# QKV projection of a float32 batch, stacked into q, k, v

A Trainium2 kernel in Tile, and a series of changes to it. Each change is traced through the code, then its result is given.

The kernel multiplies 8192 rows of `x`, taken as 32 pairs of 128-row tiles, by the 768 x 2304 weight, split into four 512-column blocks and a 256-column remainder. Pairs 0 and 1 are cast to bf16, turned by TensorE with `eye` into PSUM and copied into `xb[0]` and `xb[1]`; later pairs are turned by VectorE into `xf[p]`, then rounded to `xb[p]` and summed into `sr[p]`. The first pairs use plain bf16 products in `block`; pairs from 2 on use a seven-product scheme on half-size blocks, accumulated in PSUM and combined by ScalarE and VectorE. Weights and inputs arrive mainly on `nc.sync`, and results leave mainly from `o_pool` and `or_pool` tiles. Tile derives the semaphores from the order in which the code reads and writes each tile, and a pool's `bufs` limits how many tiles of a tag are live.

## The reference

~~~python
import numpy as np
def setup_inputs():
    batch, seq, hidden = 16, 512, 768
    return {
        "x": np.random.randn(batch, seq, hidden).astype(np.float32),
        "w_qkv": np.random.randn(hidden, 3 * hidden).astype(np.float32),
    }
def reference(x: np.ndarray, w_qkv: np.ndarray) -> np.ndarray:
    qkv = np.matmul(x, w_qkv)
    hidden = x.shape[-1]
    q = qkv[..., :hidden]
    k = qkv[..., hidden:2*hidden]
    v = qkv[..., 2*hidden:]
    return np.stack([q, k, v], axis=0).astype(np.float32)
import numpy as _np_drawn
_drawn = setup_inputs
def setup_inputs():
    _np_drawn.random.seed(16434884)
    return _drawn()
~~~

## The kernel

This version passes the check below.

~~~python
from contextlib import ExitStack
import concourse.bass as bass
import concourse.tile as tile
from concourse import mybir
from concourse.masks import make_identity
from concourse._compat import with_exitstack
@with_exitstack
def kernel_body(
    ctx: ExitStack,
    tc: tile.TileContext,
    x: bass.AP,
    w_qkv: bass.AP,
    out: bass.AP,
):
    nc = tc.nc
    P = 128
    G = 32
    B, T, H = x.shape
    M = B * T
    K = H
    N3 = w_qkv.shape[1]
    KT = K // P
    KH = KT // 2
    KC = K // 4
    NP = M // (2 * P)
    CB = 512
    REM = N3 - 4 * CB
    Q_OFF = (0, 2 * CB + REM)
    R_OFF = 2 * CB
    fp32 = mybir.dt.float32
    f32r = mybir.dt.float32r
    bf16 = mybir.dt.bfloat16
    ident = mybir.ActivationFunctionType.Identity
    add = mybir.AluOpType.add
    sub = mybir.AluOpType.subtract
    x_flat = x.rearrange("b t h -> (b t) h")
    out_flat = out.rearrange("s b t h -> s (b t) h")
    ctx.enter_context(tc.manual_schedule())
    w_pool = ctx.enter_context(tc.tile_pool(name="w", bufs=1))
    tq_pool = ctx.enter_context(tc.tile_pool(name="tq", bufs=2))
    bt_pool = ctx.enter_context(tc.tile_pool(name="bt", bufs=1))
    o_pool = ctx.enter_context(tc.tile_pool(name="o", bufs=5))
    st_pool = ctx.enter_context(tc.tile_pool(name="st", bufs=3))
    or_pool = ctx.enter_context(tc.tile_pool(name="or", bufs=2))
    xin_pool = ctx.enter_context(tc.tile_pool(name="xin", bufs=3))
    xf_pool = ctx.enter_context(tc.tile_pool(name="xf", bufs=2))
    xb_pool = ctx.enter_context(tc.tile_pool(name="xb", bufs=4))
    rem_pool = ctx.enter_context(tc.tile_pool(name="rem", bufs=1))
    s_pool = ctx.enter_context(tc.tile_pool(name="s", bufs=2))
    ps_pool = ctx.enter_context(tc.tile_pool(name="ps", bufs=8, space=bass.MemoryType.PSUM))
    tiny = w_pool.tile([P, 1], fp32, name="tiny")
    eye = w_pool.tile([P, 176], bf16, name="eye")[:, :P]
    w_rem = [w_pool.tile([P, KH, REM], bf16, name="w_rem0"), None]
    b1 = [w_pool.tile([P, KT, CB], bf16, name=f"b1_{q}") for q in range(2)]
    b22 = [w_pool.tile([P, KH, CB], f32r, name=f"b22_{q}") for q in range(2)]
    t_0 = w_pool.tile([P, 4, KH, CB], f32r, name="t_0")
    w_rem[1] = rem_pool.tile([P, KH, REM], bf16, name="w_rem1")
    ts = [[t_0[:, n] for n in range(4)], None]
    both = bt_pool.tile([P, 2, KH * CB], fp32, name="both", tag="both")
    st_first = both[:, 0].rearrange("p (j n) -> p j n", j=KH)
    bt = both[:, 1].bitcast(bf16).rearrange("p (j n) -> p j n", j=KT)
    def load_w(dst, j0, nj, off, cols):
        rows = w_qkv.rearrange("(p j) n -> p j n", j=KT)
        nc.sync.dma_start(dst, rows[:, j0:j0 + nj, off:off + cols])
    stage = {}
    def load_blocks(q, c, nj=KH):
        if q == 0:
            t = tq_pool.tile([P, KT, CB], fp32, name="st0", tag="tq")
            for j in range(0, KT, nj):
                load_w(t[:, j:j + nj], j, nj, Q_OFF[q] + c * CB, CB)
            stage[q, 0, c], stage[q, 1, c] = t[:, :KH, :], t[:, KH:, :]
        else:
            for h in range(2):
                if c == 0 and h == 0:
                    t = st_first
                else:
                    t = st_pool.tile([P, KH, CB], fp32, name="st1", tag="st")[:]
                load_w(t, h * KH, KH, Q_OFF[q] + c * CB, CB)
                stage[q, h, c] = t
    def sum_w(q, n):
        t1, t2, t3, t4 = ts[q]
        o, in0, in1 = {
            1: (t1, stage[q, 0, 1], stage[q, 0, 0]),
            2: (t2, stage[q, 1, 1], t1),
            3: (t3, stage[q, 1, 1], stage[q, 0, 1]),
            4: (t4, stage[q, 1, 0], t2),
        }[n]
        nc.vector.tensor_tensor(o, in0, in1, op=sub)
    xin, xf, xb, sr = {}, {}, {}, {}
    def load_x_half(p, h, eng):
        rows = x_flat[p * 2 * P:(p + 1) * 2 * P, :].rearrange("(g b) k -> b g k", b=G)
        for i in (2 * h, 2 * h + 1):
            eng.dma_start(xin[p][i * G:(i + 1) * G], rows[:, :, i * KC:(i + 1) * KC])
    def load_x_rows(p, parts=range(8)):
        if p not in xin:
            xin[p] = xin_pool.tile([P, 2 * P // G, KC], fp32, name="xin")
        rows = x_flat[p * 2 * P:(p + 1) * 2 * P, :].rearrange("(g b) k -> b g k", b=G)
        for n in parts:
            r, i = divmod(n, 4)
            gs = slice(r * P // G, (r + 1) * P // G)
            nc.sync.dma_start(
                xin[p][i * G:(i + 1) * G, gs], rows[:, gs, i * KC:(i + 1) * KC]
            )
    def load_x(p, other):
        xin[p] = xin_pool.tile([P, 2 * P // G, KC], fp32, name="xin")
        load_x_half(p, 0, nc.sync)
        if other is not None:
            load_x_half(p, 1, other)
    def transpose(p, cuts=(0, 8)):
        if p not in xf:
            xf[p] = xf_pool.tile([P, KT, 2 * P], fp32, name="xf")
        turned = xf[p][:].rearrange("p j (g b) -> p g j b", b=G)
        rows = xin[p][:].rearrange("p g (a j) -> p g j a", a=G)
        for g, end in zip(cuts, cuts[1:]):
            nc.vector.transpose(turned[:, g:end], rows[:, g:end])
    def load_rows(p):
        xin[p] = xin_pool.tile([P, 2, K], fp32, name="xin")
        rows = x_flat[p * 2 * P:(p + 1) * 2 * P, :]
        nc.sync.dma_start(xin[p][:], rows.rearrange("(r m) k -> m r k", m=P))
    xc, turned_rows = {}, {}
    def shared_cast(dst, src, n):
        nc.vector.tensor_copy(out=dst[:, :n], in_=src[:, :n])
        nc.scalar.activation(dst[:, n:], src[:, n:], ident)
    def cast_row(p, r, n):
        if p not in xc:
            xc[p] = s_pool.tile([P, 2, K], bf16, name="xc", tag="s")
        shared_cast(xc[p][:, r], xin[p][:, r], n)
    def turn_row(p, r):
        if r == 0:
            xb[p] = xb_pool.tile([P, KT, 2 * P], bf16, name="xb", tag="xb")
        cols = xc[p][:, r, :].rearrange("m (p j) -> m j p", j=KT)
        ps = ps_pool.tile([P, KT, P], bf16, name="ps")
        for j in range(KT):
            nc.tensor.transpose(ps[:, j, :], cols[:, j, :], eye)
        turned_rows[p, r] = ps
    def copy_row(p, r, h, eng):
        n = slice(h * KH, (h + 1) * KH)
        dst, src = xb[p][:, n, r * P:(r + 1) * P], turned_rows[p, r][:, n, :]
        if eng is nc.scalar:
            eng.activation(dst, src, ident)
        else:
            eng.tensor_copy(out=dst, in_=src)
    def round_x(p):
        xb[p] = xb_pool.tile([P, KT, 2 * P], bf16, name="xb", tag="xb")
        nc.gpsimd.tensor_copy(out=xb[p][:], in_=xf[p][:])
    act, dve = nc.scalar, nc.vector
    def round_rows(p, lo, hi, eng):
        n = slice(lo, hi)
        if lo == 0:
            xb[p] = xb_pool.tile([P, KT, 2 * P], bf16, name="xb", tag="xb")
        if eng is act:
            eng.activation(xb[p][:, :, n], xf[p][:, :, n], ident)
        else:
            eng.tensor_copy(out=xb[p][:, :, n], in_=xf[p][:, :, n])
    def sums_x(p, eng=None):
        t = xf[p]
        a11, a12 = t[:, :KH, :P], t[:, KH:, :P]
        a21, a22 = t[:, :KH, P:], t[:, KH:, P:]
        s = s_pool.tile([P, 5, KH, P], f32r, name="s")
        sr[p] = s
        sums = {
            1: lambda g: g.tensor_tensor(s[:, 1], a21, a22, op=add),
            2: lambda g: g.tensor_tensor(s[:, 2], s[:, 1], a11, op=sub),
            3: lambda g: g.tensor_tensor(s[:, 3], a11, a21, op=sub),
            0: lambda g: g.tensor_copy(out=s[:, 0], in_=a22),
            4: lambda g: g.tensor_tensor(s[:, 4], a12, s[:, 2], op=sub),
        }
        if eng is not None:
            return sums
        for n in (1, 2, 3, 0, 4):
            sums[n](nc.gpsimd)
    class Quad:
        pass
    def quad(p, q, pool=o_pool, tag="o"):
        u = Quad()
        u.p, u.q = p, q
        u.o = pool.tile([P, 2, 2 * CB], fp32, name="o", tag=tag)
        u.x = u.y = u.z = None
        return u
    def product(u, n, ps, start):
        t1, t2, t3, t4 = ts[u.q]
        if n <= 2:
            h = (n - 1) * KH
            lhs = [xb[u.p][:, h + j, :P] for j in range(KH)]
            rhs = [b1[u.q][:, h + j, :] for j in range(KH)]
        else:
            k, t = {3: (4, b22[u.q][:]), 4: (0, t4), 5: (1, t1), 6: (2, t2), 7: (3, t3)}[n]
            lhs = [sr[u.p][:, k, j, :] for j in range(KH)]
            rhs = [t[:, j, :] for j in range(KH)]
        for j in range(KH):
            nc.tensor.matmul(
                ps[:], lhs[j], rhs[j],
                start=(start and j == 0), stop=(j == KH - 1), skip_group_check=True,
            )
    def bank():
        return ps_pool.tile([P, CB], fp32, name="ps")
    def evacuate(u):
        nc.scalar.activation(u.o[:, 0, :CB], u.x[:], ident)
    def do(u, n, out=True):
        c11, c12 = u.o[:, 0, :CB], u.o[:, 0, CB:]
        c21, c22 = u.o[:, 1, :CB], u.o[:, 1, CB:]
        if n == 1:
            u.x = bank()
            product(u, 1, u.x, True)
            if out:
                evacuate(u)
        elif n == 2:
            u.z = bank()
            product(u, 2, u.z, True)
            nc.vector.tensor_tensor(c11, c11, u.z[:], op=add)
        elif n == 6:
            first = u.x is None
            if first:
                u.x = bank()
            product(u, 6, u.x, first)
            nc.scalar.activation(c12, u.x[:], ident)
        elif n == 5:
            u.y = bank()
            product(u, 5, u.y, True)
            if u.p == NP - 1:
                nc.scalar.activation(c22, u.y[:], ident)
        elif n == 7:
            product(u, 7, u.x, False)
            if u.p == NP - 1:
                nc.vector.tensor_tensor(c22, c22, u.x[:], op=add)
            else:
                nc.scalar.activation(c22, u.x[:], ident)
                nc.vector.tensor_tensor(c22, c22, u.y[:], op=add)
        elif n == 4:
            product(u, 4, u.x, False)
            nc.scalar.activation(c21, u.x[:], ident)
        elif n == 3:
            product(u, 3, u.y, False)
            nc.vector.tensor_tensor(c12, c12, u.y[:], op=add)
    def rows_of(s, p, lo, hi):
        return out_flat[s, p * 2 * P:(p + 1) * 2 * P, lo:hi].rearrange("(r m) n -> m r n", m=P)
    def store_quad(u):
        if u.q == 0:
            nc.sync.dma_start(rows_of(0, u.p, 0, H), u.o[:, :, :H])
            nc.sync.dma_start(rows_of(1, u.p, 0, 2 * CB - H), u.o[:, :, H:])
        else:
            part = 2 * H - Q_OFF[1]
            nc.sync.dma_start(rows_of(1, u.p, H - part, H), u.o[:, :, :part])
            nc.sync.dma_start(rows_of(2, u.p, 0, H), u.o[:, :, part:])
    def rem_row(p, r, ps):
        for j in range(KT):
            nc.tensor.matmul(
                ps, xb[p][:, j, r * P:(r + 1) * P], w_rem[j // KH][:, j % KH, :],
                start=(j == 0), stop=(j == KT - 1), skip_group_check=True,
            )
    def rem(p, eng=nc.sync, between=None):
        ps = ps_pool.tile([P, 2, REM], fp32, name="ps")
        rem_row(p, 0, ps[:, 0, :])
        if between is not None:
            between()
        rem_row(p, 1, ps[:, 1, :])
        def copied():
            o = or_pool.tile([P, 2, REM], fp32, name="orem")
            act.activation(o[:], ps[:], ident)
            return lambda: eng.dma_start(rows_of(1, p, R_OFF - H, R_OFF - H + REM), o[:])
        return copied
    def two(a, b, early, u=None):
        do(a, 1)
        do(b, 1, u is None)
        if u is None:
            early()
            rem(a.p)()()
        else:
            middle(u)
            copied = rem(a.p, between=lambda: third(u))
            evacuate(b)
            early()
            copied()()
            fourth(u)
            load_x(a.p + 3, nc.sync)
        do(a, 2)
        do(b, 2)
        summed(a, b)
    def summed(a, b, between={}, store=True):
        parts = {7: (1, CB, 2 * CB), 4: (1, 0, CB), 3: (0, CB, 2 * CB)}
        for i, (u, n) in enumerate(
            ((a, 6), (b, 6), (a, 5), (a, 7), (b, 5), (b, 7), (a, 4), (a, 3), (b, 4), (b, 3))
        ):
            do(u, n)
            if store == "parts" and n in parts:
                store_cols(u, *parts[n], nc.sync)
            elif n == 3 and store:
                store_quad(u)
            between.get(i, lambda: None)()
    def add_first(u):
        c12, c21, c22 = u.o[:, 0, CB:], u.o[:, 1, :CB], u.o[:, 1, CB:]
        u.z = bank()
        product(u, 1, u.z, True)
        for c in (c22, c12, c21):
            dve.tensor_tensor(c, c, u.z[:], op=add)
    def add_second(u):
        product(u, 2, u.z, False)
        act.activation(u.o[:, 0, :CB], u.z[:], ident)
        store_quad(u)
    def plain(a, b, c, d, early, rem_c, stored=False):
        add_first(a)
        add_first(b)
        rem(a.p)()()
        do(c, 1)
        do(d, 1)
        early()
        rem_c()
        do(c, 2)
        do(d, 2)
        add_second(a)
        add_second(b)
        if stored:
            for u in (c, d):
                store_cols(u, 0, 0, CB, nc.sync)
    def store_cols(u, r, lo, hi, eng):
        c = Q_OFF[u.q] + lo
        n = hi - lo
        row = (2 * u.p + r) * P
        src = u.o[:, r, lo:hi]
        left = (c // H + 1) * H - c
        if left >= n:
            dst = out_flat[c // H, row:row + P, c % H:c % H + n]
        else:
            assert 2 * left == n
            first = out_flat[c // H, row:row + P, c % H:H]
            dst = bass.AP(first.tensor, first.offset, [[H, P], [M * H - H + left, 2], [1, left]])
            src = src.rearrange("m (s n) -> m s n", s=2)
        eng.dma_start(dst, src)
    def rem_stored(p, r):
        ps = bank()
        rem_row(p, r, ps[:, :REM])
        o = or_pool.tile([P, 2, REM], fp32, name="orem")
        half = REM // 2
        nc.scalar.activation(o[:, 0, :half], ps[:, :half], ident)
        nc.vector.tensor_copy(out=o[:, 0, half:], in_=ps[:, half:REM])
        row = (2 * p + r) * P
        nc.scalar.dma_start(out_flat[1, row:row + P, R_OFF - H:R_OFF - H + REM], o[:, 0, :])
    def last(a, b):
        do(a, 1)
        do(b, 1)
        rem_stored(a.p, 0)
        for u in (a, b):
            do(u, 2)
            store_cols(u, 0, 0, CB, nc.sync)
        do(a, 6)
        do(b, 6)
        for u in (a, b):
            do(u, 5)
            do(u, 7)
            store_cols(u, 1, CB, 2 * CB, nc.sync)
        for u in (a, b):
            do(u, 4)
            store_cols(u, 1, 0, CB, nc.scalar if u is a else nc.sync)
            do(u, 3)
            store_cols(u, 0, CB, 2 * CB, nc.sync)
        rem_stored(a.p, 1)
    ND = 2
    zero = xb_pool.tile([P, CB], bf16, name="zero", tag="xb")
    nc.vector.memset(zero[:], 0.0)
    load_rows(0)
    nc.scalar.activation(tiny[:], zero[:, :1], ident)
    make_identity(nc, eye)
    load_rows(1)
    load_blocks(0, 0, 1)
    load_blocks(0, 1)
    st_rem = o_pool.tile([P, KT, REM], fp32, name="str", tag="o")
    load_w(st_rem[:], 0, KT, R_OFF, REM)
    load_x_rows(2)
    load_blocks(1, 0)
    def busy(n):
        ps = bank()
        for _ in range(n):
            nc.tensor.matmul(ps[:], zero[:, :P], zero[:], start=True, stop=True)
    def cast_j(q, c, w, j, eng=act):
        src = stage[q, j // KH, c][:, j % KH, :]
        if eng is act:
            eng.activation(w[:, j, :], src, ident)
        else:
            eng.tensor_copy(out=w[:, j, :], in_=src)
    quads = {}
    def block(q, c, w, groups, between={}):
        ps = {}
        late = []
        def finish(n):
            p, r = divmod(n, 2)
            u = quads[p, q]
            act.activation(u.o[:, r, c * CB:(c + 1) * CB], ps[n][:], ident)
        for i, (js, tiles) in enumerate(groups):
            for n in tiles:
                p, r = divmod(n, 2)
                if n not in ps:
                    ps[n] = bank()
                for j in js:
                    nc.tensor.matmul(
                        ps[n][:], xb[p][:, j, r * P:(r + 1) * P], w[:, j, :],
                        start=(j == 0), stop=(j == KT - 1), skip_group_check=True,
                    )
                if KT - 1 not in js:
                    continue
                if (p, q) not in quads:
                    quads[p, q] = quad(p, q)
                late.append(lambda n=n: finish(n))
            between.get(i, lambda: None)()
        return late
    def halves(tiles):
        return [(range(h * KH, (h + 1) * KH), tiles) for h in range(2)]
    def middle(u):
        do(u, 6)
        do(u, 5)
        act.activation(u.o[:, 1, CB:], u.y[:], ident)
    def third(u):
        c22 = u.o[:, 1, CB:]
        product(u, 7, u.x, False)
        dve.tensor_tensor(c22, c22, u.x[:], op=add)
        do(u, 3)
    def fourth(u):
        do(u, 4)
        store_quad(u)
    def ahead(p, reversed_pair):
        transpose(p)
        if reversed_pair:
            sums_x(p)
            round_x(p)
        else:
            round_x(p)
            sums_x(p)
    singles = [((0, ), (0, 1)), ((0, ), (2, 3))]
    singles += [((j, ), range(4)) for j in range(1, KT)]
    busy(10)
    for r in range(2):
        cast_row(0, r, K // 2)
    for r in range(2):
        turn_row(0, r)
    copy_row(0, 0, 0, dve)
    busy(2)
    for r in range(2):
        cast_row(1, r, 480)
    for r in range(2):
        turn_row(1, r)
    shared_cast(b1[0][:, 0], stage[0, 0, 0][:, 0, :], 288)
    copy_row(0, 1, 0, dve)
    copy_row(1, 0, 0, act)
    copy_row(1, 1, 0, dve)
    shared_cast(b1[0][:, 1], stage[0, 0, 0][:, 1, :], 320)
    for p, r in ((0, 0), (0, 1), (1, 0), (1, 1)):
        copy_row(p, r, 1, act)
    for j in range(2, KT):
        cast_j(0, 0, b1[0], j, dve)
    late0 = block(0, 0, b1[0], singles)
    cast_j(0, 1, bt, 0, dve)
    cast_j(0, 1, bt, 1, act)
    cast_j(0, 1, bt, 2, dve)
    sum_w(0, 1)
    late0[0]()
    cast_j(0, 1, bt, 3, act)
    cast_j(0, 1, bt, 4, dve)
    cast_j(0, 1, bt, 5, act)
    sum_w(0, 2)
    for f in late0[1:]:
        f()
    dve.tensor_copy(out=w_rem[0][:], in_=st_rem[:, :KH])
    nc.gpsimd.tensor_copy(out=w_rem[1][:], in_=st_rem[:, KH:])
    nc.gpsimd.tensor_copy(out=b22[0][:], in_=stage[0, 1, 1])
    late = block(0, 1, bt, [((j, ), range(4)) for j in range(KT)])
    rems = [rem(p) for p in range(2)]
    transpose(2, (0, 2, 4, 8))
    late[0]()
    late[1]()
    round_rows(2, 0, P // 2, act)
    round_rows(2, P // 2, P, act)
    rem_stores = [rems[0]()]
    late[2]()
    round_rows(2, P, 2 * P, act)
    sums = sums_x(2, dve)
    sums[0](nc.gpsimd)
    sums[1](dve)
    sums[2](dve)
    sum_w(0, 3)
    sums[3](dve)
    sums[4](dve)
    u = quad(2, 0)
    do(u, 1)
    late[3]()
    rem_stores.append(rems[1]())
    load_blocks(1, 1)
    for store in rem_stores:
        store()
    load_x_rows(3)
    for p in range(2):
        store_quad(quads[p, 0])
    load_x(4, nc.sync)
    do(u, 2)
    cast_j(1, 0, b1[1], 0)
    rem2 = rem(2)
    middle(u)
    cast_j(1, 0, b1[1], 1)
    store2 = []
    def rest():
        sum_w(0, 4)
        third(u)
        for j in range(2, KT):
            cast_j(1, 0, b1[1], j)
        for j in range(KH):
            cast_j(1, 1, bt, j)
        store2.append(rem2())
    def end():
        fourth(u)
        store2[0]()
        for j in range(KH, KT):
            cast_j(1, 1, bt, j)
    slices = [((j, ), range(4)) for j in range(KT)]
    late = block(1, 0, b1[1], slices, {0: rest, 3: end})
    t_1 = [tq_pool.tile([P, 2, KH, CB], f32r, name=f"t_1{n}", tag="tq") for n in range(2)]
    ts[1] = [t_1[n // 2][:, n % 2] for n in range(4)]
    for f in late:
        f()
    sum_w(1, 1)
    sum_w(1, 2)
    nc.gpsimd.tensor_copy(out=b22[1][:], in_=stage[1, 1, 1])
    transpose(3, (0, 4, 8))
    round_rows(3, 0, P, act)
    round_rows(3, P, 2 * P, nc.gpsimd)
    sums_x(3)
    sum_w(1, 3)
    sum_w(1, 4)
    for f in block(1, 1, bt, halves(range(4))):
        f()
    for p in range(2):
        store_quad(quads[p, 1])
    u2 = quad(2, 1, bt_pool, "both")
    do(u2, 1)
    do(u2, 2)
    def load_next(p, other):
        if p < NP:
            load_x(p, other)
    def early():
        ahead(ND + 2, False)
        load_x(ND + 3, nc.sync)
    two(quad(ND + 1, 0), quad(ND + 1, 1), early, u2)
    def early():
        ahead(ND + 3, True)
        load_x(ND + 5, nc.sync)
    two(quad(ND + 2, 0), quad(ND + 2, 1), early)
    transpose(ND + 4, (0, 4))
    for p in range(ND + 3, NP - 1, 2):
        first = p == ND + 3
        def turned():
            transpose(p + 1, (4, 8))
            round_x(p + 1)
            sums_x(p + 1)
        def early():
            ahead(p + 2, p + 2 < NP - 1)
            load_next(p + 4, nc.scalar)
        if not first:
            turned()
        load_next(p + 3, nc.sync)
        a, b = quad(p, 0), quad(p, 1)
        summed(a, b, {5: turned} if first else {}, False)
        c, d = quad(p + 1, 0), quad(p + 1, 1)
        final = p + 3 >= NP
        plain(a, b, c, d, early, lambda: rem(c.p)()(), final)
        summed(c, d, {} if final else {0: lambda: transpose(p + 3, (0, 4))}, "parts" if final else True)
    last(quad(NP - 1, 0), quad(NP - 1, 1))
_INS = ['x', 'w_qkv']
_OUTS = [((3, 16, 512, 768), 'float32')]
def kernel(**inputs):
    import numpy as _np
    import concourse.bacc as _bacc
    import concourse.tile as _tile
    from concourse import mybir as _mybir
    from concourse.bass_utils import run_bass_kernel_spmd as _run
    nc = _bacc.Bacc("TRN2", target_bir_lowering=False, num_devices=1)
    arrays, args = {}, []
    for name in _INS:
        a = _np.ascontiguousarray(inputs[name])
        if a.dtype.kind in "iu":
            a = a.astype(_np.int64)
        arrays[f"in_{name}_dram"] = a
        args.append(nc.dram_tensor(f"in_{name}_dram", a.shape, _mybir.dt.from_np(a.dtype), kind="ExternalInput").ap())
    for i, (shape, dtype) in enumerate(_OUTS):
        dt = _mybir.dt.from_np(_np.dtype(dtype))
        args.append(nc.dram_tensor(f"out_{i}_dram", shape, dt, kind="ExternalOutput").ap())
    with _tile.TileContext(nc) as tc:
        kernel_body(tc, *args)
    r = _run(nc, [arrays], core_ids=[0])
    got = tuple(r.results[0][f"out_{i}_dram"] for i in range(len(_OUTS)))
    return got[0]
~~~

## The check

Each version is built for the chip and then run in the instruction-level simulator with its race detector on. The run must end, and the outputs must be finite and agree with the reference within bounds. A version can fail by a data race (a PSUM bank conflict among them), a semaphore race, a deadlock, NaN or inf, wrong values, a read of memory that it has not written, or a refusal by the build. The simulator fills memory that was never written with NaN and refuses most reads of bytes that still belong to an earlier tile. Tile gives a tile its slot at its first write; tiles of one tag take their slots in the order in which the code first writes them, while other ready work may be reordered; a deadlock over slots is found when the kernel is built.

## Change 1, to the kernel above

~~~diff
--- before.py
+++ after.py
@@ -432,6 +432,7 @@
     for r in range(2):
         turn_row(0, r)
     copy_row(0, 0, 0, dve)
+    copy_row(0, 0, 1, act)
     busy(2)
     for r in range(2):
         cast_row(1, r, 480)
@@ -442,7 +443,7 @@
     copy_row(1, 0, 0, act)
     copy_row(1, 1, 0, dve)
     shared_cast(b1[0][:, 1], stage[0, 0, 0][:, 1, :], 320)
-    for p, r in ((0, 0), (0, 1), (1, 0), (1, 1)):
+    for p, r in ((0, 1), (1, 0), (1, 1)):
         copy_row(p, r, 1, act)
     for j in range(2, KT):
         cast_j(0, 0, b1[0], j, dve)
~~~

The change moves `copy_row(0, 0, 1, act)` from the later loop of `act` copies to just after `copy_row(0, 0, 0, dve)`, ahead of `busy(2)`. Two things are to be checked: whether each half of `turned_rows[p, r]` is still copied into `xb[p]` before `block` reads it, and whether the `dve` and `act` reads of the one PSUM bank behind `turned_rows[0, 0]` are kept apart in time.

`copy_row` with `h` = 0 takes slices `j` 0 to 2 and with `h` = 1 slices 3 to 5, so two rows of two pairs need eight calls. As (p, r, h) they now run (0,0,0), (0,0,1), (0,1,0), (1,0,0), (1,1,0), and then the loop over `((0, 1), (1, 0), (1, 1))` with `h` = 1. These are eight distinct halves, all written ahead of `late0 = block(0, 0, b1[0], singles)`, whose matmuls wait for the writers of the bytes that they read.

`turned_rows[0, 0]` holds 6 x 128 bf16 values, 1536 bytes, in one 2 KiB bank. The Trainium skill's page "PSUM — Partial Sum Buffer" says that two engines in one bank and quadrant at once collide, even when both only read. Tile serialises two engines' accesses to one bank of a tensor, so the `act` copy waits for the `dve` copy. Otherwise both copies need only the transposes of `turn_row(0, 0)`, and the `dve` and `act` halves of `cast_row(0, 0, K // 2)` that feed those stand earlier in the code. No wait points forward.

Verdict: it passes the check.

Result: the version passed the check.

## Change 2, to the kernel above

~~~diff
--- before.py
+++ after.py
@@ -364,8 +364,9 @@
     load_blocks(0, 0, 1)
     load_blocks(0, 1)
     st_rem = o_pool.tile([P, KT, REM], fp32, name="str", tag="o")
+    load_x_rows(2, (0, ))
     load_w(st_rem[:], 0, KT, R_OFF, REM)
-    load_x_rows(2)
+    load_x_rows(2, range(1, 8))
     load_blocks(1, 0)
     def busy(n):
         ps = bank()
~~~

The change splits the load of `xin[2]`, issuing part 0 before the load of `st_rem` and parts 1 to 7 after it. Two things are to be checked: whether both calls of `load_x_rows` write one `xin[2]` tile and together cover all of it, and whether the earlier first write of `xin[2]` finds a free slot without blocking the `nc.sync` loads behind it.

`load_x_rows` makes a tile only under `if p not in xin`, so the call with `(0, )` creates `xin[2]` and the call with `range(1, 8)` finds it. Each part is `divmod(n, 4)`: `r` picks groups 0 to 3 or 4 to 7, and `i` picks 32 partitions and 192 columns of `x`. Parts 0 to 7 are eight distinct pieces of 32 x 4 x 192, which together make the whole 128 x 8 x 192 tile. `transpose(2, (0, 2, 4, 8))` waits for the pieces that it reads, whichever call issued them.

`xin_pool` has `bufs=3`. `load_rows(0)` and `load_rows(1)` hold two slots, so the first write of `xin[2]` takes the third and waits for no release. `st_rem` comes from `o_pool`, where it is the first of five `o` slots, so the two tiles do not compete. Behind them `load_blocks(1, 0)` writes `st_first` and the first of three `st` slots. Every load on `nc.sync` in this stretch has a free buffer, and the queue moves on.

Verdict: it passes the check.

Result: the version passed the check.

## Change 3, to the kernel above

~~~diff
--- before.py
+++ after.py
@@ -106,13 +106,15 @@
         load_x_half(p, 0, nc.sync)
         if other is not None:
             load_x_half(p, 1, other)
-    def transpose(p, cuts=(0, 8)):
+    def transpose(p, parts=1, which=None):
         if p not in xf:
             xf[p] = xf_pool.tile([P, KT, 2 * P], fp32, name="xf")
         turned = xf[p][:].rearrange("p j (g b) -> p g j b", b=G)
         rows = xin[p][:].rearrange("p g (a j) -> p g j a", a=G)
-        for g, end in zip(cuts, cuts[1:]):
-            nc.vector.transpose(turned[:, g:end], rows[:, g:end])
+        n = 2 * P // G // parts
+        for i in range(parts) if which is None else (which, ):
+            g = i * n
+            nc.vector.transpose(turned[:, g:g + n], rows[:, g:g + n])
     def load_rows(p):
         xin[p] = xin_pool.tile([P, 2, K], fp32, name="xin")
         rows = x_flat[p * 2 * P:(p + 1) * 2 * P, :]
@@ -144,9 +146,9 @@
         xb[p] = xb_pool.tile([P, KT, 2 * P], bf16, name="xb", tag="xb")
         nc.gpsimd.tensor_copy(out=xb[p][:], in_=xf[p][:])
     act, dve = nc.scalar, nc.vector
-    def round_rows(p, lo, hi, eng):
-        n = slice(lo, hi)
-        if lo == 0:
+    def round_row(p, r, eng):
+        n = slice(r * P, (r + 1) * P)
+        if r == 0:
             xb[p] = xb_pool.tile([P, KT, 2 * P], bf16, name="xb", tag="xb")
         if eng is act:
             eng.activation(xb[p][:, :, n], xf[p][:, :, n], ident)
@@ -431,17 +433,16 @@
         cast_row(0, r, K // 2)
     for r in range(2):
         turn_row(0, r)
-    copy_row(0, 0, 0, dve)
+        copy_row(0, r, 0, dve)
     busy(2)
     for r in range(2):
         cast_row(1, r, 480)
     for r in range(2):
         turn_row(1, r)
     shared_cast(b1[0][:, 0], stage[0, 0, 0][:, 0, :], 288)
-    copy_row(0, 1, 0, dve)
-    copy_row(1, 0, 0, act)
-    copy_row(1, 1, 0, dve)
-    shared_cast(b1[0][:, 1], stage[0, 0, 0][:, 1, :], 320)
+    copy_row(1, 0, 0, dve)
+    copy_row(1, 1, 0, act)
+    cast_j(0, 0, b1[0], 1, dve)
     for p, r in ((0, 0), (0, 1), (1, 0), (1, 1)):
         copy_row(p, r, 1, act)
     for j in range(2, KT):
@@ -463,14 +464,13 @@
     nc.gpsimd.tensor_copy(out=b22[0][:], in_=stage[0, 1, 1])
     late = block(0, 1, bt, [((j, ), range(4)) for j in range(KT)])
     rems = [rem(p) for p in range(2)]
-    transpose(2, (0, 2, 4, 8))
+    transpose(2, 2)
     late[0]()
     late[1]()
-    round_rows(2, 0, P // 2, act)
-    round_rows(2, P // 2, P, act)
+    round_row(2, 0, act)
     rem_stores = [rems[0]()]
     late[2]()
-    round_rows(2, P, 2 * P, act)
+    round_row(2, 1, act)
     sums = sums_x(2, dve)
     sums[0](nc.gpsimd)
     sums[1](dve)
@@ -516,10 +516,10 @@
         f()
     sum_w(1, 1)
     sum_w(1, 2)
+    transpose(3, 2)
+    round_row(3, 0, nc.gpsimd)
     nc.gpsimd.tensor_copy(out=b22[1][:], in_=stage[1, 1, 1])
-    transpose(3, (0, 4, 8))
-    round_rows(3, 0, P, act)
-    round_rows(3, P, 2 * P, nc.gpsimd)
+    round_row(3, 1, act)
     sums_x(3)
     sum_w(1, 3)
     sum_w(1, 4)
@@ -541,11 +541,11 @@
         ahead(ND + 3, True)
         load_x(ND + 5, nc.sync)
     two(quad(ND + 2, 0), quad(ND + 2, 1), early)
-    transpose(ND + 4, (0, 4))
+    transpose(ND + 4, 2, 0)
     for p in range(ND + 3, NP - 1, 2):
         first = p == ND + 3
         def turned():
-            transpose(p + 1, (4, 8))
+            transpose(p + 1, 2, 1)
             round_x(p + 1)
             sums_x(p + 1)
         def early():
@@ -559,7 +559,7 @@
         c, d = quad(p + 1, 0), quad(p + 1, 1)
         final = p + 3 >= NP
         plain(a, b, c, d, early, lambda: rem(c.p)()(), final)
-        summed(c, d, {} if final else {0: lambda: transpose(p + 3, (0, 4))}, "parts" if final else True)
+        summed(c, d, {} if final else {0: lambda: transpose(p + 3, 2, 0)}, "parts" if final else True)
     last(quad(NP - 1, 0), quad(NP - 1, 1))
 _INS = ['x', 'w_qkv']
 _OUTS = [((3, 16, 512, 768), 'float32')]
~~~

The change gives `transpose` equal `parts`, replaces `round_rows` by `round_row`, and reorders the opening `copy_row` calls and the preparation of `xf[3]` and `b22[1]`. Two things are to be checked: whether the `parts` and `which` arguments at every call cover all of each `xf[p]` before it is read, and whether the reordered copies write every part of `xb[0]`, `xb[1]` and `b1[0]` before `block` reads them.

In `transpose`, `n` is `2 * P // G // parts`, which is 8 groups for one part and 4 for two. `transpose(2, 2)`, `transpose(3, 2)` and the plain call in `ahead` cover groups 0 to 7. `transpose(ND + 4, 2, 0)` turns groups 0 to 3 of `xf[6]`; in the first trip `p` is 5, and `turned` turns groups 4 to 7 with `transpose(p + 1, 2, 1)` before `round_x` and `sums_x`. Every trip but the last turns the first half of `xf[p + 3]` in its second `summed` call, and that pair is `p + 1` of the next trip. `round_row` reads 128 columns, exactly the four groups of one part, and its two calls fill both halves of `xb[2]` and of `xb[3]`. On `nc.gpsimd` the copy into `b22[1]` now follows `round_row(3, 0, nc.gpsimd)`, whose input and slot come from earlier calls.

The turn loop copies (0,0,0) and (0,1,0) on `dve`. Then come (1,0,0) on `dve`, (1,1,0) on `act`, and four calls with `h` = 1, which makes eight halves. `b1[0]` gets slice 0 from `shared_cast`, 288 columns plus 224, slice 1 from `cast_j` and slices 2 to 5 from the loop. All of it precedes `block` in the code, so its matmuls wait for these writers.

Verdict: it passes the check.

Result: the version passed the check.

## Change 4, on top of change 3

~~~diff
--- before.py
+++ after.py
@@ -366,8 +366,9 @@
     load_blocks(0, 0, 1)
     load_blocks(0, 1)
     st_rem = o_pool.tile([P, KT, REM], fp32, name="str", tag="o")
+    load_x_rows(2, (0, ))
     load_w(st_rem[:], 0, KT, R_OFF, REM)
-    load_x_rows(2)
+    load_x_rows(2, range(1, 8))
     load_blocks(1, 0)
     def busy(n):
         ps = bank()
~~~

The change issues part 0 of the load of `xin[2]` before the load of `st_rem` and the other seven parts after it. Two things are to be checked: whether the first write of `xin[2]` can take its slot at the earlier place in the `nc.sync` queue, and whether the two `load_x_rows` calls fill every part of the tile that `transpose(2, 2)` reads.

On `nc.sync` the order of first writes is `xin[0]`, `xin[1]`, the two `tq` tiles, then `xin[2]` and `st_rem`. `xin_pool` has three slots and two are taken by `load_rows(0)` and `load_rows(1)`, so part 0 writes into the free third one at once. `st_rem` draws on `o_pool`, where no `o` tile has yet been written and five slots are free. Neither load waits for a release, and the seven other parts go to a tile that already has its slot.

In `load_x_rows` the test `if p not in xin` is true for the call with `(0, )` and false for the call with `range(1, 8)`, so one tile receives both. Parts 0 to 3 have `r` = 0 and fill groups 0 to 3 on partitions 0 to 127 in four steps of 32; parts 4 to 7 have `r` = 1 and fill groups 4 to 7. `transpose(2, 2)` reads groups 0 to 3 and then 4 to 7, and each instruction waits for the four loads that wrote its bytes. Nothing unwritten is read.

Verdict: it passes the check.

Result: the version passed the check.

## Change 5, to the kernel above

~~~diff
--- before.py
+++ after.py
@@ -431,17 +431,16 @@
         cast_row(0, r, K // 2)
     for r in range(2):
         turn_row(0, r)
-    copy_row(0, 0, 0, dve)
+        copy_row(0, r, 0, (dve, nc.gpsimd)[r])
     busy(2)
     for r in range(2):
         cast_row(1, r, 480)
     for r in range(2):
         turn_row(1, r)
     shared_cast(b1[0][:, 0], stage[0, 0, 0][:, 0, :], 288)
-    copy_row(0, 1, 0, dve)
-    copy_row(1, 0, 0, act)
-    copy_row(1, 1, 0, dve)
-    shared_cast(b1[0][:, 1], stage[0, 0, 0][:, 1, :], 320)
+    copy_row(1, 0, 0, dve)
+    copy_row(1, 1, 0, act)
+    cast_j(0, 0, b1[0], 1, dve)
     for p, r in ((0, 0), (0, 1), (1, 0), (1, 1)):
         copy_row(p, r, 1, act)
     for j in range(2, KT):
~~~

The change puts the first-half copies of both rows of pair 0 in the `turn_row` loop, on `dve` and `nc.gpsimd`, and reassigns the copies for pair 1 and `b1[0][:, 1]`. Two things are to be checked: whether every engine given to `copy_row` can read the memory that holds `turned_rows`, and whether all of `xb[0]`, `xb[1]` and `b1[0]` is written before `block` reads it.

`turn_row` places its result in `ps_pool.tile([P, KT, P], bf16, name="ps")`, and `ps_pool` is made with `space=bass.MemoryType.PSUM`. The new call is `copy_row(0, r, 0, (dve, nc.gpsimd)[r])`. For `r` = 0 the engine is `dve`, which reads PSUM. For `r` = 1 it is `nc.gpsimd`; it is not `nc.scalar`, so `copy_row` takes its `else` branch and issues `eng.tensor_copy(out=dst, in_=src)` with `src` a slice of `turned_rows[0, 1]`.

The Trainium skill's page "PSUM — Partial Sum Buffer" gives GpSimd no PSUM read or write port and says that such an operand is refused. The copy of slices 0 to 2 of row 1 therefore has no legal form on this engine.

The second place is in order: the calls with `h` = 0 name both rows of both pairs, the loop with `h` = 1 names the same four, and `b1[0]` gets slice 0 from `shared_cast`, slice 1 from `cast_j` and slices 2 to 5 from the loop. The kernel stops earlier, at the GpSimd copy, while it is being built.

Verdict: the build refuses it.

Result: the version was refused by the build.

~~~text
ValueError: I-170 (InstTensorCopy): ins[0], tensor 'ps_163', is in PSUM, which the Pool engine (nc.gpsimd) cannot read or write, and the compiler refuses it. Issue this instruction on nc.vector or nc.scalar, or give it a tensor in SBUF
  line 583, in kernel: kernel_body(tc, *args)
  line 434, in kernel_body: copy_row(0, r, 0, (dve, nc.gpsimd)[r])
  line 142, in copy_row: eng.tensor_copy(out=dst, in_=src)
~~~

## Change 6, on top of change 3

~~~diff
--- before.py
+++ after.py
@@ -433,17 +433,19 @@
         cast_row(0, r, K // 2)
     for r in range(2):
         turn_row(0, r)
-        copy_row(0, r, 0, dve)
+    copy_row(0, 0, 0, dve)
+    copy_row(0, 0, 1, act)
     busy(2)
     for r in range(2):
         cast_row(1, r, 480)
     for r in range(2):
         turn_row(1, r)
     shared_cast(b1[0][:, 0], stage[0, 0, 0][:, 0, :], 288)
-    copy_row(1, 0, 0, dve)
-    copy_row(1, 1, 0, act)
-    cast_j(0, 0, b1[0], 1, dve)
-    for p, r in ((0, 0), (0, 1), (1, 0), (1, 1)):
+    copy_row(0, 1, 0, dve)
+    copy_row(1, 0, 0, act)
+    copy_row(1, 1, 0, dve)
+    shared_cast(b1[0][:, 1], stage[0, 0, 0][:, 1, :], 320)
+    for p, r in ((0, 1), (1, 0), (1, 1)):
         copy_row(p, r, 1, act)
     for j in range(2, KT):
         cast_j(0, 0, b1[0], j, dve)
~~~

The change reorders the `copy_row` calls for pairs 0 and 1, brings `copy_row(0, 0, 1, act)` ahead of `busy(2)`, and casts `b1[0][:, 1]` with `shared_cast`. Two things are to be checked: whether the `dve` and `act` reads of the bank behind `turned_rows[0, 0]` are ordered, and whether the listed calls together write all eight halves of `xb[0]` and `xb[1]`.

`copy_row(0, 0, 0, dve)` reads slices 0 to 2 of `turned_rows[0, 0]`, and `copy_row(0, 0, 1, act)` reads slices 3 to 5. The tile is 1536 bytes in a single 2 KiB bank, and its 128 partitions span all four quadrants, so overlapping reads by VectorE and ScalarE would collide. Tile tracks accesses by bank within a tensor and puts a wait between the two copies. The wait runs from the later call to the earlier one, and the `dve` copy itself needs only the six transposes of `turn_row(0, 0)`, which come before it. The order is fixed and closes no circle.

As (p, r, h) the list is (0,0,0), (0,0,1), (0,1,0), (1,0,0), (1,1,0), then `h` = 1 for (0,1), (1,0) and (1,1). Dropping (0,0) from the loop matches its earlier call, and the eight halves are all distinct. `b1[0][:, 1]` is filled by `shared_cast` as 320 columns on VectorE and 192 on ScalarE. `block` follows all of these calls, and its matmuls wait for the writes that they read.

Verdict: it passes the check.

Result: the version passed the check.

## Change 7, on top of change 4

~~~diff
--- before.py
+++ after.py
@@ -434,7 +434,7 @@
         cast_row(0, r, K // 2)
     for r in range(2):
         turn_row(0, r)
-        copy_row(0, r, 0, dve)
+        copy_row(0, r, 0, (dve, nc.gpsimd)[r])
     busy(2)
     for r in range(2):
         cast_row(1, r, 480)
~~~

The change issues the first-half copy of row 1 of pair 0 on `nc.gpsimd` instead of `dve`, leaving row 0 on `dve`. Two things are to be checked: whether the matmuls of `block` wait for both engines' writes to `xb[0]`, and whether each engine passed to `copy_row` has access to the `ps_pool` tile that it reads.

`block` reads `xb[p][:, j, r * P:(r + 1) * P]`. For tile `n` = 1 and `j` 0 to 2 that is columns 128 to 255 of `xb[0]`, the destination of the copy with `p` = 0, `r` = 1, `h` = 0. Tile tracks the writer of those bytes whichever engine issues it, and the call stands ahead of `block`, so the matmuls would wait for `dve` and `nc.gpsimd` alike. The first place raises no fault.

`turned_rows[0, 1]` is a `ps_pool` tile, and that pool has `space=bass.MemoryType.PSUM`. In `(dve, nc.gpsimd)[r]` the index 1 selects `nc.gpsimd`, and `copy_row` sends every engine other than `nc.scalar` to `eng.tensor_copy(out=dst, in_=src)`. The Trainium skill's page "GPSIMD Engine Reference" lists PSUM access for this engine as none. The instruction names a PSUM source on an engine with no path to PSUM, so the build cannot accept it, and the kernel ends at the second trip of the turn loop.

Verdict: the build refuses it.

Result: the version was refused by the build.

~~~text
ValueError: I-170 (InstTensorCopy): ins[0], tensor 'ps_163', is in PSUM, which the Pool engine (nc.gpsimd) cannot read or write, and the compiler refuses it. Issue this instruction on nc.vector or nc.scalar, or give it a tensor in SBUF
  line 585, in kernel: kernel_body(tc, *args)
  line 437, in kernel_body: copy_row(0, r, 0, (dve, nc.gpsimd)[r])
  line 144, in copy_row: eng.tensor_copy(out=dst, in_=src)
~~~

## Change 8, on top of change 4

~~~diff
--- before.py
+++ after.py
@@ -434,7 +434,8 @@
         cast_row(0, r, K // 2)
     for r in range(2):
         turn_row(0, r)
-        copy_row(0, r, 0, dve)
+    copy_row(0, 0, 0, dve)
+    copy_row(0, 0, 1, act)
     busy(2)
     for r in range(2):
         cast_row(1, r, 480)
~~~

The change replaces the looped `copy_row(0, r, 0, dve)` by `copy_row(0, 0, 0, dve)` and `copy_row(0, 0, 1, act)` after the loop. Two things are to be checked: whether `turned_rows[0, 0]` still holds its data at every later `copy_row` that reads it, and whether the calls that remain write every half of both rows of `xb[0]` before `block` reads them.

`turned_rows[0, 0]` is one `ps` tile, released only after its last reader. That is the second `copy_row(0, 0, 1, act)`, reached through the loop over `((0, 0), (0, 1), (1, 0), (1, 1))`. Up to there six `ps` tiles have been made against eight slots, so no later one has to wait for its slot. The repeated call writes the same values to the same bytes of `xb[0]` before `block` reads them, which is harmless.

For pair 0 the calls that remain are (r, h) = (0,0) on `dve`, (0,1) on `act` twice, and (1,1) on `act`. The removed line ran for `r` = 0 and `r` = 1, and only its `r` = 0 half has a replacement. No call has `r` = 1 with `h` = 0, so `xb[0][:, 0:3, 128:256]` is never written.

In `block(0, 0, b1[0], singles)` the first group is `((0, ), (0, 1))`. Tile `n` = 0 reads columns 0 to 127 of slice 0, which are written. Tile `n` = 1 has `p` = 0 and `r` = 1, and its matmul reads `xb[0][:, 0, 128:256]`. That is the first read of the unwritten bytes of `xb[0]`.

Verdict: it reads memory that it has not written, or goes out of bounds.

Result: the version read memory that it had not written, or went out of bounds.

~~~text
RuntimeError: Attempt to read data for sbuf tensor xb_154 (id: 25) accessed memory that's uninitialized
~~~

## Change 9, to the kernel above

~~~diff
--- before.py
+++ after.py
@@ -431,17 +431,16 @@
         cast_row(0, r, K // 2)
     for r in range(2):
         turn_row(0, r)
-    copy_row(0, 0, 0, dve)
+        copy_row(0, r, 0, dve)
     busy(2)
     for r in range(2):
         cast_row(1, r, 480)
     for r in range(2):
         turn_row(1, r)
     shared_cast(b1[0][:, 0], stage[0, 0, 0][:, 0, :], 288)
-    copy_row(0, 1, 0, dve)
-    copy_row(1, 0, 0, act)
-    copy_row(1, 1, 0, dve)
-    shared_cast(b1[0][:, 1], stage[0, 0, 0][:, 1, :], 320)
+    copy_row(1, 0, 0, dve)
+    copy_row(1, 1, 0, act)
+    cast_j(0, 0, b1[0], 1, dve)
     for p, r in ((0, 0), (0, 1), (1, 0), (1, 1)):
         copy_row(p, r, 1, act)
     for j in range(2, KT):
~~~

The change copies the first half of each row of pair 0 on `dve` right after its `turn_row`, exchanges engines for pair 1, and casts `b1[0][:, 1]` on `dve` alone. Two things are to be checked: whether every half of `xb[0]` and `xb[1]` is still written before `block` reads it, and whether the new engine orders leave no wait that depends on a later instruction.

In the turn loop `copy_row(0, r, 0, dve)` runs for both values of `r`. After the turns of pair 1 come (1,0) on `dve` and (1,1) on `act` with `h` = 0, and the loop on `act` adds `h` = 1 for all four rows. Eight halves fill `xb[0]` and `xb[1]`. For `b1[0]`, slice 0 is split 288 and 224 by `shared_cast`, slice 1 is one `cast_j` on `dve`, and slices 2 to 5 follow. All stand before `block`, whose matmuls wait for them.

On `dve` the two copies of pair 0 now precede its share of `cast_row(1, r, 480)`. Each copy waits for `turn_row(0, r)`, which needs `cast_row(0, r, K // 2)`, earlier on both engines. `turn_row(1, r)` then waits for casts ahead of it, and the copies of pair 1 wait for those turns. An `act` copy with `h` = 1 that shares a bank with a `dve` copy waits for that earlier copy. Six `ps` tiles precede `block` in eight slots, and all their readers come first. Every wait points back, so none can close a circle.

Verdict: it passes the check.

Result: the version passed the check.
